# A change to a kernel

A Trainium2 kernel in raw Bass. Each change is traced through the code before it is run; then its result is given, and at the end why.

## The inputs

From the reference program:

~~~python
D_MODEL = 1024
BATCH = 1
SEQ = 512
DEPTH = 2
D_MIX = D_MODEL
N_MIXERS = 4
GROUP_WIDTH = D_MIX // N_MIXERS
N_GROUP_HEADS = 4
HEAD_DIM = GROUP_WIDTH // N_GROUP_HEADS
N_IN_SLICES = 10
D_IN = N_IN_SLICES * GROUP_WIDTH
LRU_CONV = 4
LRU_C = 8.0
HGRN_CHUNK = 64
POOL_WINDOWS = (2, 4, 8, 16)
SCONV_WIDTH = 3
D_FF = 2816
N_EXPERTS = 8
TOP_K = 2
D_FF_EXPERT = 3584
ROW_BLOCK = 128
NORM_EPS = 1e-6
HEAD_NORM_EPS = 1e-5
N_DENSE = (DEPTH + 1) // 2
N_MOE = DEPTH // 2
kernel_name = 'hybrid_lru_hgrn2_pool_sconv_moe'
F32 = jnp.float32
_drawn_inputs = setup_inputs
def setup_inputs(seed: int = 0) -> dict:
    key = jax.random.key(seed)
    ks = jax.random.split(key, 32)
    def nrm(k, shape, fan_in):
        return jax.random.normal(k, shape, F32) * (fan_in ** -0.5)
    u = jax.random.uniform(ks[9], (DEPTH, GROUP_WIDTH), F32, minval=0.9, maxval=0.999)
    a0 = u ** (1.0 / LRU_C)
    lru_lambda = jnp.log(a0) - jnp.log1p(-a0)
    return {
        'x': jax.random.normal(ks[0], (BATCH, SEQ, D_MODEL), F32),
        'w_in': nrm(ks[1], (DEPTH, D_MODEL, D_IN), D_MODEL),
        'w_out': nrm(ks[2], (DEPTH, D_MIX, D_MODEL), D_MIX),
        'lru_conv_w': nrm(ks[3], (DEPTH, LRU_CONV, GROUP_WIDTH), LRU_CONV),
        'lru_conv_b': 0.01 * jax.random.normal(ks[4], (DEPTH, GROUP_WIDTH), F32),
        'lru_w_a': nrm(ks[5], (DEPTH, N_GROUP_HEADS, HEAD_DIM, HEAD_DIM), HEAD_DIM),
        'lru_b_a': 0.01 * jax.random.normal(ks[6], (DEPTH, GROUP_WIDTH), F32),
        'lru_w_x': nrm(ks[7], (DEPTH, N_GROUP_HEADS, HEAD_DIM, HEAD_DIM), HEAD_DIM),
        'lru_b_x': 0.01 * jax.random.normal(ks[8], (DEPTH, GROUP_WIDTH), F32),
        'lru_lambda': lru_lambda,
        'hgrn_lower_bounds': 0.1 * jax.random.normal(ks[10], (DEPTH, GROUP_WIDTH), F32),
        'hgrn_norm_g': 1.0 + 0.02 * jax.random.normal(ks[11], (DEPTH, HEAD_DIM), F32),
        'pool_w': nrm(ks[12], (DEPTH, len(POOL_WINDOWS), HEAD_DIM, HEAD_DIM), HEAD_DIM),
        'pool_scale': 1.0 + 0.1 * jax.random.normal(ks[13], (DEPTH, GROUP_WIDTH), F32),
        'sconv_w': nrm(ks[14], (DEPTH, SCONV_WIDTH, GROUP_WIDTH), SCONV_WIDTH),
        'norm_mix_g': 1.0 + 0.02 * jax.random.normal(ks[15], (DEPTH, D_MODEL), F32),
        'norm_ffn_g': 1.0 + 0.02 * jax.random.normal(ks[16], (DEPTH, D_MODEL), F32),
        'ffn_w_gate': nrm(ks[17], (N_DENSE, D_MODEL, D_FF), D_MODEL),
        'ffn_w_up': nrm(ks[18], (N_DENSE, D_MODEL, D_FF), D_MODEL),
        'ffn_w_down': nrm(ks[19], (N_DENSE, D_FF, D_MODEL), D_FF),
        'moe_w_router': nrm(ks[20], (N_MOE, D_MODEL, N_EXPERTS), D_MODEL),
        'moe_w1': nrm(ks[21], (N_MOE, N_EXPERTS, D_MODEL, D_FF_EXPERT), D_MODEL),
        'moe_w3': nrm(ks[22], (N_MOE, N_EXPERTS, D_MODEL, D_FF_EXPERT), D_MODEL),
        'moe_w2': nrm(ks[23], (N_MOE, N_EXPERTS, D_FF_EXPERT, D_MODEL), D_FF_EXPERT),
        'final_norm_g': 1.0 + 0.02 * jax.random.normal(ks[24], (D_MODEL,), F32),
    }
def setup_inputs(seed=0):
    import zlib
    import numpy as np
    out = dict(_drawn_inputs(seed))
    spreads = {}
    factors = {'lru_b_a': 46.381,
     'lru_b_x': 50.467,
     'hgrn_lower_bounds': 4.547,
     'hgrn_norm_g': 3.12,
     'final_norm_g': 8.139}
    for name, (base, spread) in spreads.items():
        noise = np.random.default_rng([zlib.crc32(name.encode()), seed]).standard_normal(out[name].shape)
        drawn = base * np.exp(spread * noise) if base else spread * noise
        out[name] = __import__('jax').numpy.asarray(drawn.astype(out[name].dtype))
    for name, factor in factors.items():
        out[name] = (out[name] * factor).astype(out[name].dtype)
    return out
~~~

## The kernel

This version passes the check below. Parts that the changes do not touch are left out, as marked.

~~~python
from contextlib import ExitStack
import numpy as np
import concourse.bass as bass
from concourse import mybir
F32 = mybir.dt.float32
F32R = mybir.dt.float32r
I32 = mybir.dt.int32
U32 = mybir.dt.uint32
U8 = mybir.dt.uint8
ALU = mybir.AluOpType
ACT = mybir.ActivationFunctionType
AX = mybir.AxisListType
P = 128
D = 1024
KT = D // P
T = 512
NT = T // P
DEPTH = 2
GW = 256
CT = GW // P
# ... lines 21 to 23 left out
NE = 8
# ... lines 25 to 27 left out
PIECE = 2048
A_X, A_G, Q, FG, V, O_G, PL, SB, SC, SX = range(10)
ORDER = [FG, Q, V, A_X, O_G, A_G, SC, SX, SB, PL]
N_IN = len(ORDER)
N_OUT = D // GW
# ... lines 33 to 35 left out
MOE0 = LAYER1 + N_IN + N_OUT
CW = 512
EC = FE // CW
NW = P + 32
IP = 6 * EC
AHEAD = 4
TAIL = NW - P
MAX_BLOCKS = (2 * T + NE * (P - 1)) // P
MAX_ITEMS = MAX_BLOCKS
LEVELS = 8
# ... lines 46 to 55 left out
NPAR = _at
MC_ONES, MC_LOWER, MC_IOTA, MC_ZERO, MC_TOK, MC_N, MC_E, MC_LIMIT = 0, 128, 256, 264, 272, 276, 404, 412
MC_ROW = MC_LIMIT + NE * NT
NMC = MC_ROW + NW
class At:
# ... lines 61 to 67 stand in the diff
        def at(name, shape, dt, offset):
            return nc.alloc_sbuf_tensor_at(name, shape, dt, offset=offset)
        def size(shape, dt):
# ... lines 71 to 74 left out
        def sb(name, shape, dt=F32):
            t = at(name, shape, dt, base[0])
            base[0] += size(shape, dt)
            return t
        def sem(name):
            return ctx.enter_context(nc.semaphore(name))
        raw = sb("raw", [P, 3, PIECE])
        w_his = sb("w_hi", [P, 3, PIECE], F32R)
        w_los = sb("w_lo", [P, 3, PIECE], F32R)
        h = sb("h", [P, NT, D])
        idt = sb("idt", [P, P])
        small = sb("small", [P, 96])
        acts0 = base[0]
        act_hi = sb("act_hi", [P, KT, T], F32R)
        act_lo = sb("act_lo", [P, KT, T], F32R)
        mask = sb("mask", [P, LEVELS, P], U8)
        par = sb("par", [P, NPAR])
        state = sb("state", [P, NT, CT, HD])
        ssq, var, rstd = small[:, 0:4], small[:, 4:8], small[:, 8:12]
        coef = small[:, 12:14]
        lbs = small[:, 14:16]
        omlb = small[:, 16:18]
# ... lines 97 to 99 left out
        mix0 = base[0]
        full = [P, CT, T]
        keys = sb("keys", full)
        decay = sb("decay", full)
# ... lines 104 to 114 left out
        mult = sb("mult", full)
# ... lines 116 to 128 left out
        hid_hi = at("hid_hi", [P, 2, T], F32R, d0 + 8192)
        o = (mix0 + 7 * 4096)
        hid_lo = at("hid_lo", [P, 2, T], F32R, o)
        base[0] = acts0
# ... lines 133 to 135 left out
        gate_e, hid_e = gated[:, 0:CW], gated[:, 4 * NW:4 * NW + CW]
        gate_n, hid_n = (gated[:, i * 4 * NW:(i + 1) * 4 * NW].rearrange("p (f t) -> p f t", f=4) for i in range(2))
        assert base[0] <= mix0
# ... lines 139 to 150 stand in the diff
        wr_lo = at("wr_lo", [P, KT, NE], F32R, yturned0 + 4864)
        pick = at("pick", [P, NT, NW], F32, base[0])
        ht_flat = sb("ht", [P, 2 * 4 * NW], F32R)
# ... lines 154 to 169 stand in the diff
        piece_early = [sem(f"piece_early{i}") for i in range(6)]
        piece_late = [sem(f"piece_late{i}") for i in range(6)]
        w_hi_done = sem("w_hi_done")
        w_hi_half = sem("w_hi_half")
        w_lo_done = sem("w_lo_done")
# ... lines 175 to 188 left out
        h_ready = sem("h_ready")
# ... lines 190 to 258 left out
        idx_zeroed = sem("idx_zeroed")
# ... lines 260 to 262 left out
        xg_loaded = [sem(f"xg_loaded{i}") for i in range(2)]
        xt_tr = sem("xt_tr")
# ... lines 265 to 272 left out
        gain_loaded = sem("gain_loaded")
# ... lines 274 to 282 left out
        item_out = sem("item_out")
        y_stored = sem("y_stored")
        yacc_free = sem("yacc_free")
        mult_zeroed = sem("mult_zeroed")
# ... lines 287 to 292 stand in the diff
        def f32(ap):
            return ap.bitcast(F32)
        def pcol(name, i):
# ... lines 296 to 317 left out
        block = ctx.enter_context(nc.Block())
        @block.sync
        def _(sp):
            for i in range(NT):
                sp.dma_start(h[:, i, :], x[0, i * P:(i + 1) * P, :]).then_inc(x_loaded[i], 16)
                if i == 1:
                    sp.dma_start(grow, norm_rows[0].partition_broadcast(P)).then_inc(grow_first, 16)
            def load(n, src, k=KT):
                if n >= 3:
                    sp.wait_ge(w_lo_done, n - 2)
# ... lines 328 to 330 left out
            for layer in range(DEPTH):
# ... lines 332 to 341 left out
                if layer == 0:
                    with sp.Fori(0, DC) as c:
                        for j in range(3):
                            n = DENSE0 + j
                            sp.wait_ge(w_lo_done, c * 3 + (n - 2))
# ... lines 347 to 355 left out
            def expert(n, e, first=False):
                def load_piece(p, c_, which):
                    kind, half = which
                    at_, slot = n * IP + p, p_static[0] % 6
                    if first and p_static[0] < 3:
                        sp.wait_ge(w_lo_done, MOE0 + p_static[0] - 2)
                    elif first and p_static[0] == 3:
                        sp.wait_ge(logits_turned, 1)
                    else:
                        sp.wait_ge(w_lo_done, at_ + (MOE0 - 5))
# ... lines 366 to 389 left out
            n_items = sp.value_load(items[0:1, 32:33], min_val=2, max_val=MAX_ITEMS)
            with sp.Fori(1, n_items) as n:
                expert(n, sp.value_load(items[0:1, bass.ds(n, 1)], min_val=0, max_val=NE - 1))
            for j in range(AHEAD):
                sp.wait_ge(w_lo_done, n_items * IP + (MOE0 + j - 5))
                sp.sem_inc(piece_early[j], 16)
                sp.sem_inc(piece_late[j], 16)
            for i in range(NT):
                sp.wait_ge(out_rows, i + 1)
                sp.dma_start(out[0, i * P:(i + 1) * P, :], yacc[:, i % 2, :]).then_inc(out_stored[i % 2], 16)
            for i in range(2):
                sp.wait_ge(out_stored[i], 32)
        @block.gpsimd
        def _(pool):
            pool.dma_start(idt[:, :], ident).then_inc(const_loaded, 16)
            pool.wait_ge(raw_loaded[0], 16)
            pool.dma_start(par[:, :], params[0]).then_inc(par_loaded, 16)
            pool.dma_start(igate.rearrange("p c (l t) -> p (c l) t", t=P), masks).then_inc(masks_loaded, 16)
# ... lines 408 to 414 stand in the diff
            pool.dma_start(par[:, :], params[1]).then_inc(par_loaded, 16)
            pool.memset(mult[:, :, :], 0.0).then_inc(mult_zeroed, 1)
            pool.wait_ge(mult_zeroed, 1)
# ... lines 418 to 423 stand in the diff
            pool.dma_start(grow, norm_rows[3].partition_broadcast(P)).then_inc(grow_loaded, 16)
            pool.wait_ge(w_used, MOE0)
            pool.dma_start(mcon[:, :], moe_const).then_inc(moe_const_loaded, 16)
            pool.dma_start(wr[:, :, :], w_router[0].rearrange("(k p) e -> p k e", p=P)) \
                .then_inc(moe_const_loaded, 16)
            for i in range(NT):
                pool.wait_ge(rows_done, 12 + i + 1)
                pool.dma_start(hn_dram[i * P:(i + 1) * P, :], rows_of(3, i)).then_inc(hn_stored[i % 2], 16)
            pool.wait_ge(slots_ready, 1)
            pool.wait_ge(idx_zeroed, 16)
            for i in range(NT):
                for j in range(2):
                    pool.indirect_dma_start(
                        idx_dram, bass.IndirectOffsetOnAxis(ap=slots[:, i, j:j + 1], axis=0),
                        tokens[:, i:i + 1], None).then_inc(scattered, 16)
            pool.wait_ge(scattered, 16 * 2 * NT)
            by_block = idx_dram.rearrange("(m p) o -> p (m o)", p=P)
            pool.dma_start(idx[:, :], by_block, allow_slow_non_contiguous=True).then_inc(idx_loaded, 16)
# ... lines 442 to 448 stand in the diff
                n_rows = (P, TAIL)[b]
                pool.tensor_copy(col[0:n_rows, b:b + 1], idx[0:n_rows, bass.ds(block + b, 1)]).then_inc(col_ready, 1)
                pool.wait_ge(col_ready, n * 2 + (b + 1))
                pool.nop(nofuse=True)
# ... lines 453 to 459 stand in the diff
                for b in range(2):
                    pool.wait_ge(xt_tr, n * 2 + (b + 1))
                    gather(n, block, b)
                block = pool.value_load(items[0:1, bass.ds(n + 16, 1)], min_val=0, max_val=MAX_BLOCKS - 1)
                pool.wait_ge(item_out, n * 4 + 8)
                pool.nop(nofuse=True)
                pool.dma_start(y_dram[bass.ds(block * P, P), :], yacc[:, 0, :]).then_inc(y_stored, 16)
# ... lines 467 to 483 stand in the diff
                pe.matmul(o_, lhi, rhi, start=start, stop=False)
                pe.matmul(o_, lhi, rlo, start=False, stop=False)
                return pe.matmul(o_, llo, rhi, start=False, stop=stop)
            def whi(n, k=KT):
                return w_his[:, n % 3, :].rearrange("p (k n) -> p k n", k=k)
            def wlo(n, k=KT):
                return w_los[:, n % 3, :].rearrange("p (k n) -> p k n", k=k)
# ... lines 491 to 493 left out
            def norm_transposes(m):
                for i in range(NT):
# ... lines 496 to 498 left out
                    for k in range(KT):
                        if i == 0 and k >= 4 and m % 2:
                            pe.wait_ge(h_ready, 4 * (m // 2) + k - 3)
# ... lines 502 to 506 left out
            def project(layer, i):
                s, n = ORDER[i], layer * LAYER1 + i
                pe.wait_ge(*((w_lo_done, n + 1) if n else (first_lo, 1)))
                for u in range(2):
# ... lines 511 to 519 left out
                    else:
                        for k in range(KT):
                            if i == 0 and u == 0:
                                pe.wait_ge(in_lo, (2 * layer) * KT + k + 1)
                                if n == 0 and k == KT // 2:
                                    pe.wait_ge(w_lo_done, 1)
# ... lines 526 to 572 left out
            def hgrn_tail(layer):
                first = layer * LAYER1 + N_IN
                pe.wait_ge(pl_read, 2 * (layer + 1))
                pe.wait_ge(w_lo_done, first + 1)
# ... lines 577 to 586 left out
                pe.wait_ge(w_lo_done, first + 2)
# ... lines 588 to 751 left out
            def item_one(n):
# ... lines 753 to 774 left out
                pe.sem_inc(gate_ps, EC)
                pe.sem_inc(up_ps, EC)
                pe.sem_inc(yt_tr, 2)
            def pairs_of(t):
                return t.rearrange("p (a t) -> p a t", a=2)
            def turned_up(kind, f, p, c_at):
                bank = 4 * kind + f
                for k in range(KT):
                    hi_ = slot_hi[(p + k // 4) % 6].rearrange("p (k n) -> p k n", k=4)
                    lo_ = slot_lo[(p + k // 4) % 6].rearrange("p (k n) -> p k n", k=4)
                    if f == 0 and k % 4 == 0:
                        pe.wait_ge(w_lo_done, c_at + (MOE0 + p + k // 4 + 1))
# ... lines 787 to 790 left out
                if f == 1:
                    last.then_inc((gate_ps, up_ps)[kind], 1)
                elif f == 3:
                    last.then_inc(w_used, 2)
            def turned_down(d, p, c_at):
                bank = (4 + d) % 8
                for f in range(4):
                    if d == 0 and f % 2 == 0:
                        pe.wait_ge(w_lo_done, c_at + (MOE0 + p + f // 2 + 1))
# ... lines 800 to 809 left out
            def item_turned(n):
                pe.wait_ge(xt_lo_done, n * 2 + 2)
                for kind in range(2):
                    if kind:
                        pe.wait_ge(item_out, n * 4 + 4)
# ... lines 815 to 848 left out
                pe.sem_inc(t_done, 2 * EC)
            spin(ps[:, 7, 0:P], 13)
            pe.wait_ge(pick_ready, 1)
            for k in range(KT):
# ... lines 853 to 855 left out
                if k in (5, KT - 1):
                    last.then_inc(xt_tr, 1)
# ... lines 858 to 860 left out
            n_items = pe.value_load(items[0:1, 32:33], min_val=2, max_val=MAX_ITEMS)
            pe.reg_load(turned_next, items[0:1, 48:49])
            with pe.Fori(0, n_items) as n:
                with pe.If(pe.snap(turned_next, min_val=0, max_val=1) > 0):
# ... lines 865 to 870 stand in the diff
            def link(ins):
                chain[0] += 1
                ins.then_inc(act_chain, 1)
                act.wait_ge(act_chain, chain[0])
            def round_piece(n):
# ... lines 876 to 878 left out
                act.activation(w_his[:, n % 3, :], raw[:, n % 3, :], ACT.Copy).then_inc(w_hi_done, 1)
            act.wait_ge(tables_ready, 1)
            act.activation(var[:, 0:1], var[:, 0:1], ACT.Sqrt)
            def norm(m):
                junk = xs[1].rearrange("p c t -> p (c t)") if m < 4 else gated[:, 0:D]
                for i in range(NT):
# ... lines 885 to 888 left out
                    else:
                        act.wait_ge(h_ready, 4 * (m // 2) + i + 1)
# ... lines 891 to 894 left out
                    act.activation(var[:, i:i + 1], var[:, i:i + 1], ACT.Sqrt).then_inc(sd_done, 1)
            def norm_evac(m):
                act.wait_ge(tr_done, 4 * (m + 1))
                for k in range(KT):
# ... lines 899 to 902 left out
                    act.activation(act_hi[:, k, :], ps[:, k, :], ACT.Copy).then_inc(in_hi, 1)
# ... lines 904 to 910 left out
            def mixers(layer):
                first = layer * LAYER1
                norm(2 * layer)
                if layer == 0:
                    act.wait_ge(raw_first, 16)
                    act.activation(w_his[:, 0, 0:PIECE // 2], raw[:, 0, 0:PIECE // 2], ACT.Copy).then_inc(first_hi, 1)
# ... lines 917 to 928 left out
                for i in range(1, N_IN):
# ... lines 930 to 946 left out
                    if i == 8:
                        act.wait_ge(m2_ready, layer + 1)
                        act.activation(mult[:, :, :], mult[:, :, :], ACT.Sqrt, scale=-1.0).then_inc(mult_ready, 1)
# ... lines 950 to 967 left out
                for r, (k, src) in enumerate(((6, scv), (0, mult))):
                    act.wait_ge(y_ready, 3 * layer + r + 1)
                    act.activation(act_hi[:, k:k + 2, :], src[:, :, :], ACT.Copy).then_inc(y_hi, 1)
# ... lines 971 to 974 left out
                act.activation(xflat[:, 512:768], ps[:, 5, 0:256], ACT.Copy).then_inc(klt_ready, 1)
# ... lines 976 to 1028 left out
            def turned_rows(b, n):
                act.wait_ge(xt_tr, n * 2 + (b + 1))
# ... lines 1031 to 1034 left out
                act.activation(xt[:, :, 0, b * P:b * P + (P, TAIL)[b]], x_, ACT.Copy).then_inc(xt_hi_done, 1)
            def picked_rows(j):
                act.wait_ge(xt_tr, j + 1)
# ... lines 1038 to 1041 left out
                else:
                    act.activation(xt[:, 6:8, 0, :], ps[:, 2, 0:2 * NW].rearrange("p (k t) -> p k t", t=NW),
                                   ACT.Copy).then_inc(xt_hi_done, 1)
            def gate_turned(q, pair):
                b = 2 * pair
                act.activation(gate_n[:, b:b + 2, :], ps[:, b:b + 2, 0:NW], ACT.Copy).then_inc(ga_ready, 1)
# ... lines 1048 to 1051 left out
            def hidden_turned(q, at_, p):
                act.wait_ge(he_ready, q * 2 + 2)
                act.wait_ge(w_used, at_.pieces + (MOE0 + p))
                act.activation(ht_n[:, :, 0, :], hid_n, ACT.Copy).then_inc(ht_hi_done, 2)
# ... lines 1056 to 1058 left out
            act.activation(rt[:, 9, 4:8], rt[:, 9, 4:8], ACT.Exp).then_inc(par_act, 1)
# ... lines 1060 to 1065 left out
            n_items = act.value_load(items[0:1, 32:33], min_val=2, max_val=MAX_ITEMS)
            def item_one(n):
# ... lines 1068 to 1071 left out
                act.wait_ge(w_used, start_.pieces + (MOE0 + 2))
# ... lines 1073 to 1075 left out
                with act.Fori(0, EC - 1) as c:
# ... lines 1077 to 1080 left out
                    act.wait_ge(w_used, at_.pieces + (MOE0 + 6))
# ... lines 1082 to 1089 left out
            def item_turned(n):
# ... lines 1091 to 1096 left out
                act.wait_ge(w_used, start_.pieces + (MOE0 + 2))
# ... lines 1098 to 1103 left out
                with act.Fori(0, EC - 1) as c:
# ... lines 1105 to 1109 left out
                    act.wait_ge(w_used, at_.pieces + (MOE0 + 6))
# ... lines 1111 to 1120 left out
                act.wait_ge(yacc_free, n * 2 + 2)
                for half in range(2):
                    act.wait_ge(yt_tr, n * 2 + (half + 1))
                    o_ = slice(half * 512, (half + 1) * 512)
                    act.activation(yacc[:, 0, o_], ps[:, 4 + half, :], ACT.Copy).then_inc(item_out, 1)
                    act.activation(yacc[0:TAIL, 1, o_], ps[0:TAIL, 6 + half, :], ACT.Copy).then_inc(item_out, 1)
            with act.Fori(0, n_items) as n:
                turned_form = act.value_load(items[0:1, bass.ds(n + 48, 1)], min_val=0, max_val=1)
                with act.If(turned_form > 0):
# ... lines 1130 to 1135 stand in the diff
            chain = [0]
            def link(ins):
                chain[0] += 1
                ins.then_inc(dve_chain, 1)
                dve.wait_ge(dve_chain, chain[0])
            def rest_piece(n):
                dve.wait_ge(w_hi_done, n + 1)
                dve.tensor_tensor(w_los[:, n % 3, :], raw[:, n % 3, :], f32(w_his[:, n % 3, :]), ALU.subtract) \
                    .then_inc(w_lo_done, 1)
            dve.memset(var[:, :], 1.0).then_inc(tables_ready, 1)
# ... lines 1146 to 1148 left out
            def norm_var(m, i):
                dve.wait_ge(ssq_done, 4 * m + i + 1)
                dve.tensor_scalar(var[:, i:i + 1], ssq[:, i:i + 1], 1.0 / D, EPS, ALU.mult, ALU.add) \
                    .then_inc(var_done, 1)
            def norm_row(m, i):
                dve.wait_ge(sd_done, 4 * m + i + 1)
                link(dve.reciprocal(rstd[:, i:i + 1], var[:, i:i + 1]))
                if i == 0:
                    if m < 4:
                        dve.wait_ge(*((grow_loaded, 16 * m) if m else (grow_first, 16)))
                    else:
                        dve.wait_ge(gain_loaded, 16)
                if m < 4:
                    if i >= 2 and m < 3:
                        dve.wait_ge(tr_done, 4 * m + i - 1)
                    dve.scalar_tensor_tensor(rows_of(m, i), h[:, i, :], rstd[:, i:i + 1], grow,
                                             ALU.mult, ALU.mult).then_inc(rows_done, 1)
                else:
                    if i >= 2:
                        dve.wait_ge(out_stored[i % 2], 16)
                    dve.scalar_tensor_tensor(yacc[:, i % 2, :], h[:, i, :], rstd[:, i:i + 1], growf[:, :],
                                             ALU.mult, ALU.mult).then_inc(out_rows, 1)
# ... lines 1171 to 1173 left out
            def norm_evac(m):
                for k in range(KT):
                    if m == 0 and k == KT // 2:
                        dve.wait_ge(w_hi_done, 1)
                        dve.tensor_tensor(w_los[:, 0, PIECE // 2:PIECE], raw[:, 0, PIECE // 2:PIECE],
                                          f32(w_his[:, 0, PIECE // 2:PIECE]), ALU.subtract).then_inc(w_lo_done, 1)
# ... lines 1180 to 1185 left out
            def coefficients(layer):
# ... lines 1187 to 1195 left out
                dve.tensor_tensor(tmp[:, 4:6], lb1, tmp[:, 8:10], ALU.subtract).then_inc(par_dve, 1)
# ... lines 1197 to 1224 left out
            def level_exponents(layer, lv):
# ... lines 1226 to 1230 left out
                dve.tensor_tensor(e_right, right, mid, ALU.subtract).then_inc(ex_ready, 1)
# ... lines 1232 to 1253 left out
            def mixers(layer):
                first = layer * LAYER1
                if layer == 0:
                    norm(0)
                    dve.wait_ge(first_hi, 1)
                    dve.tensor_tensor(w_los[:, 0, 0:PIECE // 2], raw[:, 0, 0:PIECE // 2],
                                      f32(w_his[:, 0, 0:PIECE // 2]), ALU.subtract).then_inc(first_lo, 1)
# ... lines 1261 to 1283 left out
                for i in range(1, N_IN):
# ... lines 1285 to 1294 left out
                    if i == 8:
                        dve.wait_ge(xs_ready, LEVELS * (layer + 1))
                        last = decay[:, :, :].rearrange("p c (n t) -> p (c n) t", t=P)
                        dve.tensor_tensor(ex[1].rearrange("p c (n t) -> p (c n) t", t=P),
                                          last[:, :, P - 1:P].broadcast_to([P, CT * NT, P]), last,
                                          ALU.subtract).then_inc(gl_ready, 1)
                    if i < 9:
                        rest_piece(first + i + 2)
                    if i == 4:
                        dve.wait_ge(dve_chain, chain[0])
                        for ct in range(CT):
                            link(dve.tensor_scalar(x_in[:, ct, :], lru_in[:, ct, 3:3 + T], pcol("conv_w", 6 + ct),
                                                   pcol("conv_b", ct), ALU.mult, ALU.add))
                            for j in (2, 1, 0):
                                ins = dve.scalar_tensor_tensor(
                                    x_in[:, ct, :], lru_in[:, ct, j:j + T], pcol("conv_w", 2 * j + ct),
# ... lines 1311 to 1314 left out
                    if i == 6:
                        dve.wait_ge(og_ready, 2 * layer + 2)
                        g = par[:, COLS["norm_g"]:COLS["norm_g"] + GW].unsqueeze(1).broadcast_to([P, NT, GW])
# ... lines 1318 to 1324 stand in the diff
                            .then_inc(m2_ready, 1)
                        link(dve.tensor_tensor(igate[:, :, :], igate[:, :, :], x_in, ALU.mult))
                        for ct in range(CT):
                            link(dve.tensor_scalar(scv[:, ct, :], sxv[:, ct, 2:2 + T], pcol("sconv_w", 4 + ct),
                                                   None, ALU.mult))
                            for j in (1, 0):
                                link(dve.scalar_tensor_tensor(
                                    scv[:, ct, :], sxv[:, ct, j:j + T], pcol("sconv_w", 2 * j + ct),
# ... lines 1333 to 1354 left out
                    elif s == SB:
# ... lines 1356 to 1359 left out
                        dve.sem_inc(y_ready, 1)
                        dve.sem_inc(y_ready, 1)
# ... lines 1362 to 1435 left out
                for half in range(2):
                    s_ = slice(half * 512, (half + 1) * 512)
# ... lines 1438 to 1529 left out
            dve.tensor_tensor(rt[:, CH, :], rt[:, OH1, :], rt[:, OH2, :], ALU.add).then_inc(route_ready, 1)
            dve.tensor_tensor(rt[:, 9, 4:8], m2, m1, ALU.subtract).then_inc(route_ready, 1)
            slot_hi = [w_his[:, (MOE0 + j) % 3, :] for j in range(3)] + [w_hi2[:, j, :] for j in range(3)]
            slot_lo = [w_los[:, (MOE0 + j) % 3, :] for j in range(3)] + [w_lo2[:, j, :] for j in range(3)]
            def rest_ahead(p, at_):
# ... lines 1535 to 1539 left out
                dve.tensor_tensor(slot_lo[p % 6][:, half:PIECE], raw6(p)[:, half:PIECE],
                                  f32(slot_hi[p % 6][:, half:PIECE]), ALU.subtract).then_inc(w_lo_done, 1)
            def picked_rows(j):
# ... lines 1543 to 1548 left out
                else:
                    dve.tensor_tensor(xt[:, 6:8, 1, :], ps[:, 2, 0:2 * NW].rearrange("p (k t) -> p k t", t=NW),
                                      f32(xt[:, 6:8, 0, :]), ALU.subtract).then_inc(xt_lo_done, 1)
            rest_ahead(0, None)
            dve.wait_ge(rank_done, 1)
            cnt, blocks, blocks_to, first_block = (rt[:, 13, 8 * i:8 * i + 8] for i in range(4))
# ... lines 1555 to 1573 left out
            dve.tensor_copy(tokens[:, :], mcon[:, MC_TOK:MC_TOK + NT]).then_inc(slots_ready, 1)
# ... lines 1575 to 1603 left out
            link(dve.tensor_copy(items[0:1, 32:33], items_to[:, NE - 1:NE]))
            dve.tensor_copy(items[0:1, 0:32], rt[0:1, 18, :]).then_inc(items_ready, 1)
# ... lines 1606 to 1609 left out
            rest_ahead(3, None)
            dve.wait_ge(par_act, DEPTH + 1)
            g1, g2 = rt[:, 12, 0:4], rt[:, 12, 4:8]
# ... lines 1613 to 1618 stand in the diff
                    .then_inc(he_ready, step)
            def turned(b, q, step):
                dve.wait_ge(ht_hi_done, q * 2 + (b + 1))
                dve.tensor_tensor(ht[:, :, 1, :], ps[:, 4, :].rearrange("p (f t) -> p f t", t=P),
                                  f32(ht[:, :, 0, :]), ALU.subtract) \
                    .then_inc(ht_lo_done, step)
            def turned_rows(b, n):
# ... lines 1626 to 1631 left out
                dve.tensor_tensor(xt[:, :, 1, t_], x_, f32(xt[:, :, 0, t_]), ALU.subtract).then_inc(xt_lo_done, 1)
            def add(b, half, step):
                bank = ((5, 6), (7, 5))[b][half]
                s_ = slice(half * 512, (half + 1) * 512)
                dve.tensor_tensor(yacc[:, b, s_], yacc[:, b, s_], ps[:, bank, :], ALU.add).then_inc(y_added, step)
# ... lines 1637 to 1660 left out
            dve.sem_inc(y_added, 4)
            dve.sem_inc(item_out, 4)
            n_items = dve.value_load(items[0:1, 32:33], min_val=2, max_val=MAX_ITEMS)
            def rows_complete(q):
                dve.wait_ge(y_added, q * 4 + 8)
                dve.sem_inc(item_out, 4)
                dve.sem_inc(gs_ready, 2 * EC)
                dve.sem_inc(us_ready, 2 * EC)
                dve.sem_inc(uv_ready, 2 * EC)
                dve.sem_inc(ga_ready, 2 * EC)
                dve.sem_inc(ya_ready, 4 * EC)
            def item_one(n):
                for p in range(4, 8):
                    rest_ahead(p, n * IP)
                dve.wait_ge(w_used, n * IP + (MOE0 + 4))
                hidden(0, n * EC, 2)
                with dve.Fori(0, EC - 1) as c:
# ... lines 1678 to 1683 left out
                    dve.wait_ge(w_used, at_ + (MOE0 + 8))
# ... lines 1685 to 1687 left out
                    dve.wait_ge(yacc_free, n * 2 + 2)
                    dve.wait_ge(y_ps, q * 3 + 3)
                    add(0, 0, 2)
                    dve.wait_ge(w_used, at_ + (MOE0 + 10))
# ... lines 1692 to 1700 left out
                dve.wait_ge(w_used, at_ + (MOE0 + 6))
                add(0, 1, 2)
                rows_complete(q)
            def item_turned(n):
# ... lines 1705 to 1712 left out
                dve.wait_ge(w_used, n * IP + (MOE0 + 4))
                hidden_turned(n * EC, 1)
                rest_turned(n * EC)
                with dve.Fori(0, EC - 1) as c:
# ... lines 1717 to 1725 left out
                    dve.wait_ge(w_used, at_ + (MOE0 + 8))
                    hidden_turned(q + 1, 1)
                    rest_ahead(12, at_)
                    dve.wait_ge(yacc_free, n * 2 + 2)
# ... lines 1730 to 1734 left out
                    dve.wait_ge(w_used, at_ + (MOE0 + 10))
# ... lines 1736 to 1745 left out
                dve.wait_ge(w_used, at_ + (MOE0 + 6))
                add_turned(q, 3)
                rest_ahead(9, at_)
            with dve.Fori(0, n_items) as n:
                turned_form = dve.value_load(items[0:1, bass.ds(n + 48, 1)], min_val=0, max_val=1)
                with dve.If(turned_form > 0):
# ... lines 1752 to 1776 stand in the diff
        return v.reshape(-1, P).T
    packed = []
    for layer in range(DEPTH):
        par = np.zeros((P, NPAR), np.float32)
# ... lines 1781 to 1802 left out
    masks = np.zeros((P, LEVELS, P), np.float32)
# ... lines 1804 to 1806 left out
        half = 1 << (lv - 1)
        masks[:, lv] = (s // (2 * half) == t // (2 * half)) & (s // half % 2 == 0) & (t // half % 2 == 1)
    mc = np.zeros((P, NMC), np.float32)
    mc[:, MC_ONES:MC_ONES + P] = 1
    mc[:, MC_LOWER:MC_LOWER + P] = s < t
    mc[:, MC_IOTA:MC_IOTA + NE] = np.arange(NE) - NE
    mc[:, MC_TOK:MC_TOK + NT] = s + P * np.arange(NT)
    mc[:, MC_N:MC_N + 128] = np.arange(128) // NE
    mc[:, MC_E:MC_E + NE] = np.arange(NE)
    limits = np.tile(P * np.arange(NT), (NE, 1))
    limits[0, 0] = -1
    mc[:, MC_LIMIT:MC_LIMIT + NE * NT] = limits.reshape(-1)
    mc[:, MC_ROW:MC_ROW + NW] = np.arange(NW)
# ... lines 1820 to 1826 stand in the diff
    from concourse.bass_utils import run_bass_kernel_spmd as _run
    nc = _bacc.Bacc("TRN2", target_bir_lowering=False, num_devices=1)
    arrays, args = {}, []
    for name, a in lay_out(inputs).items():
        a = np.ascontiguousarray(a)
        arrays[f"in_{name}_dram"] = a
        args.append(nc.dram_tensor(f"in_{name}_dram", a.shape, mybir.dt.from_np(a.dtype), kind="ExternalInput").ap())
    args.append(nc.dram_tensor("out_0_dram", (1, T, D), F32, kind="ExternalOutput").ap())
# ... lines 1835 to 1837 left out
~~~

## The check

Each version is built for the chip and then run in the instruction-level simulator with its race detector on. The run must end, and the outputs must be finite and agree with the reference within bounds. A version can fail by a data race, a semaphore race, a deadlock, NaN or inf, wrong values, a read of memory that it has not written, or a refusal by the build. The simulator fills memory that was never written with NaN and refuses most reads of bytes that still belong to an earlier tile.

## Change 1, to the kernel above

~~~diff
--- before.py
+++ after.py
@@ -61,7 +61,7 @@
     def __init__(self, pieces, rounds):
         self.pieces, self.rounds = pieces, rounds
 def build(nc, x, w_in, w_out, w_gate, w_up, w_down, w_router, w1, w3, w2, norm_rows, params, ident,
-          masks, moe_const, zeros, out):
+          masks, moe_const, no_token, token_row, out):
     ctx = ExitStack()
     with ctx:
         base = [(nc.sbuf_base + 63) // 64 * 64]
@@ -139,12 +139,16 @@
         base[0] = mix0
         w_hi2 = sb("w_hi2", [P, 3, PIECE], F32R)
         w_lo2 = sb("w_lo2", [P, 3, PIECE], F32R)
-        comb = [at(f"comb{i}", [P, D], F32, mix0 + i * 4096) for i in range(8)]
         yacc = sb("yacc", [P, 2, D])
+        xg0 = base[0]
         xg = [sb(f"xg{i}", [P, D]) for i in range(2)]
         yturned0 = base[0]
         yturned = sb("yturned", [P, KT, NW])
-        growf = yturned.rearrange("p k n -> p (k n)")[:, 0:D]
+        assert 2 * T <= D
+        chosen = at("chosen", [P, 2, T], F32R, xg0)
+        growf = xg[1]
+        last_hi = [w_his[:, b, 0:D] for b in range(2)]
+        last_lo = [w_los[:, b, 0:D] for b in range(2)]
         fold = at("fold", [P, CW], F32, yturned0)
         rtw = at("rtw", [1, 5, 128], F32, yturned0 + 2048)
         wr_hi = at("wr_hi", [P, KT, NE], F32R, yturned0 + 4608)
@@ -154,16 +158,18 @@
         ht = ht_flat[:, 0:2 * CW].rearrange("p (f a t) -> p f a t", f=4, a=2)
         ht_n = ht_flat.rearrange("p (f a t) -> p f a t", f=4, a=2)
         mcon = sb("mcon", [P, NMC])
+        token_at = mcon[:, 0:T]
         wr = sb("wr", [P, KT, NE])
         idx = sb("idx", [P, MAX_BLOCKS + 1], U32)
         col = sb("col", [P, 2], U32)
+        colf = sb("colf", [P, 2])
         slots = sb("slots", [P, NT, 2], U32)
         tokens = sb("tokens", [P, NT], U32)
         items = sb("items", [1, 64], I32)
         rt = sb("rt", [P, 20, NT * NE])
         assert base[0] <= nc.sbuf_usable_end
         ps = ctx.enter_context(nc.psum_tensor("ps", [P, 8, 512], F32))
-        hn_dram = nc.dram_tensor("hn_rows", (T, D), F32, kind="Internal").ap()
+        hn_dram = nc.dram_tensor("hn_rows", (T + 1, D), F32, kind="Internal").ap()
         y_dram = nc.dram_tensor("y_rows", ((MAX_BLOCKS + 1) * P, D), F32, kind="Internal").ap()
         idx_dram = nc.dram_tensor("row_tokens", ((MAX_BLOCKS + 1) * P, 1), U32, kind="Internal").ap()
         raw_loaded = [sem(f"raw_loaded{i}") for i in range(3)]
@@ -287,6 +293,15 @@
         y_zeroed = sem("y_zeroed")
         comb_loaded = [sem(f"comb_loaded{i}") for i in range(8)]
         out_rows = sem("out_rows")
+        token_rows = sem("token_rows")
+        chosen_ready = sem("chosen_ready")
+        gates_final = sem("gates_final")
+        early_added = sem("early_added")
+        early_scaled = sem("early_scaled")
+        tail_ready = sem("tail_ready")
+        last_hi_done = sem("last_hi_done")
+        last_lo_done = sem("last_lo_done")
+        spread_done = sem("spread_done")
         out_stored = [sem(f"out_stored{i}") for i in range(2)]
         read_done = {FG: e_ready, Q: qf_ready, V: v_ready, A_X: ax_read, O_G: og_ready, A_G: ag_ready,
                      "gate": gates_ready, SC: sc_ready, SX: sx_read, SB: sb_read, PL: pl_read}
@@ -408,7 +423,7 @@
             pool.wait_ge(masks_loaded, 16)
             pool.tensor_copy(mask[:, :, :], igate.rearrange("p c (l t) -> p (c l) t", t=P)) \
                 .then_inc(mask_ready, 1)
-            pool.dma_start(idx_dram, zeros).then_inc(idx_zeroed, 16)
+            pool.dma_start(idx_dram, no_token).then_inc(idx_zeroed, 16)
             pool.wait_ge(ds_done, 1)
             pool.dma_start(grow, norm_rows[1].partition_broadcast(P)).then_inc(grow_loaded, 16)
             pool.wait_ge(w_used, DENSE0)
@@ -418,6 +433,7 @@
             pool.dma_start(y_dram.rearrange("(m p) d -> p m d", p=P),
                            mult.rearrange("p c t -> p (c t)").unsqueeze(1).broadcast_to([P, MAX_BLOCKS + 1, D])) \
                 .then_inc(y_zeroed, 16)
+            pool.dma_start(hn_dram[T:T + 1, :], mult[0:1].rearrange("p c t -> p (c t)")).then_inc(y_zeroed, 16)
             pool.wait_ge(rows_done, 8)
             pool.dma_start(grow, norm_rows[2].partition_broadcast(P)).then_inc(grow_loaded, 16)
             pool.wait_ge(ds_done, 2)
@@ -442,7 +458,7 @@
             pool.wait_ge(idx_loaded, 16)
             for i in range(2):
                 pool.wait_ge(hn_stored[i], 32)
-            pool.wait_ge(y_zeroed, 16)
+            pool.wait_ge(y_zeroed, 32)
             pool.wait_ge(items_ready, 1)
             n_items = pool.value_load(items[0:1, 32:33], min_val=2, max_val=MAX_ITEMS)
             def gather(n, block, b):
@@ -453,7 +469,7 @@
                 pool.indirect_dma_start(xg[b][0:n_rows, :], None, hn_dram,
                                         bass.IndirectOffsetOnAxis(ap=col[0:n_rows, b:b + 1], axis=0)) \
                     .then_inc(xg_loaded[b], 16)
-            with pool.Fori(0, n_items) as n:
+            with pool.Fori(0, n_items - 1) as n:
                 pool.memset(yacc[:, :, :], 0.0).then_inc(yacc_free, 1)
                 pool.memset(yturned[:, :, :], 0.0).then_inc(yacc_free, 1)
                 block = pool.value_load(items[0:1, bass.ds(n + 17, 1)], min_val=0, max_val=MAX_BLOCKS - 1)
@@ -467,17 +483,42 @@
                 pool.dma_start(y_dram[bass.ds(block * P + P, TAIL), :], yacc[0:TAIL, 1, :]).then_inc(y_stored, 16)
                 pool.wait_ge(y_stored, n * 32 + 32)
                 pool.nop(nofuse=True)
-            pool.wait_ge(w_lo_done, n_items * IP + (MOE0 + AHEAD))
+            pool.memset(yacc[:, :, :], 0.0).then_inc(yacc_free, 1)
+            pool.memset(yturned[:, :, :], 0.0).then_inc(yacc_free, 1)
+            block = pool.value_load(items[0:1, bass.ds(n_items + 15, 1)], min_val=0, max_val=MAX_BLOCKS - 1)
+            pool.dma_start(token_at[:, :], token_row.partition_broadcast(P)).then_inc(token_rows, 16)
             for b in range(2):
-                pool.wait_ge(xg_loaded[b], n_items * 16)
+                pool.tensor_copy(colf[:, b:b + 1], idx[:, bass.ds(block + b, 1)]).then_inc(chosen_ready, 1)
+            pool.wait_ge(chosen_ready, 2)
+            pool.wait_ge(token_rows, 16)
+            pool.wait_ge(xt_tr, n_items * 2)
+            pool.wait_ge(gates_final, 1)
             pool.nop(nofuse=True)
             for i in range(NT):
                 for j in range(2):
-                    pool.indirect_dma_start(comb[2 * i + j][:, :], None, y_dram,
+                    if i:
+                        pool.wait_ge(early_added, 2 * (i - 1) + j + 1)
+                        pool.nop(nofuse=True)
+                    pool.indirect_dma_start(xg[j][:, :], None, y_dram,
                                             bass.IndirectOffsetOnAxis(ap=slots[:, i, j:j + 1], axis=0)) \
                         .then_inc(comb_loaded[2 * i + j], 16)
-                if i == 0:
-                    pool.dma_start(growf[:, :], norm_rows[4].partition_broadcast(P)).then_inc(gain_loaded, 16)
+                for j in range(2):
+                    pool.wait_ge(comb_loaded[2 * i + j], 16)
+                    if j:
+                        pool.wait_ge(early_added, 2 * i + 1)
+                    pool.tensor_scalar(xg[j][:, :], xg[j][:, :], rt[:, 12, 4 * j + i:4 * j + i + 1], None, ALU.mult) \
+                        .then_inc(early_scaled, 1)
+                    pool.wait_ge(early_scaled, 2 * i + j + 1)
+                    pool.tensor_tensor(h[:, i, :], xg[j][:, :], h[:, i, :], ALU.add).then_inc(early_added, 1)
+            pool.wait_ge(early_added, 2 * NT)
+            for b in range(2):
+                pool.tensor_scalar(chosen[:, b, :], token_at[:, :], colf[:, b:b + 1], None, ALU.is_equal) \
+                    .then_inc(chosen_ready, 1)
+            pool.dma_start(growf[:, :], norm_rows[4].partition_broadcast(P)).then_inc(gain_loaded, 16)
+            pool.wait_ge(gain_loaded, 16)
+            pool.wait_ge(chosen_ready, 4)
+            for b in range(2):
+                pool.dma_start(token_at[0:1, b * 8:b * 8 + 8], token_row[:, 0:8]).then_inc(xg_loaded[b], 16)
         @block.tensor
         def _(pe):
             def mm3(o_, lhi, llo, rhi, rlo, start, stop):
@@ -865,6 +906,25 @@
                     item_turned(n)
                 with pe.Else():
                     item_one(n)
+            pe.wait_ge(chosen_ready, 4)
+            pe.wait_ge(tail_ready, 1)
+            for i in range(NT):
+                to = slice(i * P, (i + 1) * P)
+                for half in range(2):
+                    s_ = slice(half * 512, (half + 1) * 512)
+                    if i == 0:
+                        pe.wait_ge(last_lo_done, half + 1)
+                    pe.matmul(ps[:, 2 * i + half, :], chosen[:, 0, to], last_hi[0][:, s_], start=True, stop=False)
+                    pe.matmul(ps[:, 2 * i + half, :], chosen[:, 0, to], last_lo[0][:, s_], start=False, stop=False)
+                for half in range(2):
+                    s_ = slice(half * 512, (half + 1) * 512)
+                    if i == 0 and half == 0:
+                        pe.wait_ge(last_lo_done, 3)
+                    pe.matmul(ps[:, 2 * i + half, :], chosen[0:TAIL, 1, to], last_hi[1][0:TAIL, s_],
+                              start=False, stop=False)
+                    last = pe.matmul(ps[:, 2 * i + half, :], chosen[0:TAIL, 1, to], last_lo[1][0:TAIL, s_],
+                                     start=False, stop=True)
+                last.then_inc(spread_done, 1)
         @block.scalar
         def _(act):
             chain = [0]
@@ -1130,6 +1190,12 @@
                     item_turned(n)
                 with act.Else():
                     item_one(n)
+            act.wait_ge(tail_ready, 1)
+            for half in range(2):
+                s_ = slice(half * 512, (half + 1) * 512)
+                act.activation(last_hi[0][:, s_], yacc[:, 0, s_], ACT.Copy).then_inc(last_hi_done, 1)
+            act.activation(last_hi[1][0:TAIL, :], yacc[0:TAIL, 1, :], ACT.Copy).then_inc(last_hi_done, 1)
+            act.activation(var[:, 0:1], var[:, 0:1], ACT.Sqrt)
             norm(4)
         @block.vector
         def _(dve):
@@ -1318,7 +1384,7 @@
                         link(dve.tensor_tensor(ogate[:, :, :], ogate[:, :, :], g, ALU.mult))
                     if i == 8:
                         if layer:
-                            dve.wait_ge(y_zeroed, 16)
+                            dve.wait_ge(y_zeroed, 32)
                         dve.wait_ge(ta_ready, 4 * (layer + 1))
                         link(dve.tensor_tensor(mult[:, :, :], r_gate, r_gate, ALU.mult))
                         dve.scalar_tensor_tensor(mult[:, :, :], mult[:, :, :], 1.0, tanh_l, ALU.add, ALU.mult) \
@@ -1613,6 +1679,15 @@
             link(dve.tensor_scalar(rt[:, 12, 8:12], rt[:, 9, 4:8], 1.0, None, ALU.add))
             link(dve.reciprocal(g1, rt[:, 12, 8:12]))
             link(dve.tensor_tensor(g2, rt[:, 9, 4:8], g1, ALU.mult))
+            starts, last_start, in_last = rt[:, 15, 8:16], rt[:, 15, 16:17], rt[:, 15, 20:24]
+            g_last = rt[:, 12, 16:20]
+            link(dve.scalar_tensor_tensor(starts, blocks, 0.0, first_block, ALU.is_gt, ALU.mult))
+            link(dve.tensor_reduce(last_start, starts, AX.X, ALU.max))
+            link(dve.tensor_scalar(last_start, last_start, float(P), None, ALU.mult))
+            link(dve.tensor_scalar(in_last, rt[:, 16, 0:4], last_start, None, ALU.is_ge))
+            link(dve.tensor_tensor(g_last, g1, g2, ALU.subtract))
+            link(dve.tensor_tensor(g_last, g_last, in_last, ALU.mult))
+            dve.tensor_tensor(g_last, g_last, g2, ALU.add).then_inc(gates_final, 1)
             def hidden(b, q, step):
                 dve.wait_ge(se_ready, q * 2 + (b + 1))
                 dve.tensor_tensor(hid_e, gate_e, ps[:, 2 * b + 1, :], ALU.mult) \
@@ -1752,25 +1827,29 @@
                     item_turned(n)
                 with dve.Else():
                     item_one(n)
-            def combine(i, j):
-                dve.wait_ge(comb_loaded[2 * i + j], 16)
-                ins = dve.scalar_tensor_tensor(h[:, i, :], comb[2 * i + j][:, :], (g1, g2)[j][:, i:i + 1], h[:, i, :],
-                                               ALU.mult, ALU.add)
-                if j:
-                    ins.then_inc(h_ready, 1)
-                else:
-                    link(ins)
-            for i in range(NT + 1):
-                if i < NT:
-                    combine(i, 0)
-                if i:
-                    norm_var(4, i - 1)
-                if i < NT:
-                    combine(i, 1)
-                if i:
-                    norm_row(4, i - 1)
+            dve.wait_ge(item_out, n_items * 4 + 4)
+            dve.sem_inc(tail_ready, 1)
+            for half in range(2):
+                s_ = slice(half * 512, (half + 1) * 512)
+                dve.wait_ge(last_hi_done, half + 1)
+                dve.tensor_tensor(last_lo[0][:, s_], yacc[:, 0, s_], f32(last_hi[0][:, s_]), ALU.subtract) \
+                    .then_inc(last_lo_done, 1)
+            dve.wait_ge(last_hi_done, 3)
+            dve.tensor_tensor(last_lo[1][0:TAIL, :], yacc[0:TAIL, 1, :], f32(last_hi[1][0:TAIL, :]), ALU.subtract) \
+                .then_inc(last_lo_done, 1)
+            dve.wait_ge(early_added, 2 * NT)
+            def spread(i):
+                dve.wait_ge(spread_done, i + 1)
+                dve.scalar_tensor_tensor(h[:, i, :], ps[:, 2 * i:2 * i + 2, :].rearrange("p a d -> p (a d)"),
+                                         g_last[:, i:i + 1], h[:, i, :], ALU.mult, ALU.add).then_inc(h_ready, 1)
+            spread(0)
+            for i in range(NT):
+                if i < NT - 1:
+                    spread(i + 1)
+                norm_var(4, i)
+                norm_row(4, i)
 _INS = ["x", "w_in", "w_out", "ffn_w_gate", "ffn_w_up", "ffn_w_down", "moe_w_router", "moe_w1",
-        "moe_w3", "moe_w2", "norm_rows", "params", "ident", "masks", "moe_const", "zeros"]
+        "moe_w3", "moe_w2", "norm_rows", "params", "ident", "masks", "moe_const", "no_token", "token_row"]
 def lay_out(inputs):
     a = {k: np.ascontiguousarray(v) for k, v in inputs.items()}
     def cols(v):
@@ -1820,7 +1899,8 @@
     norm_rows = np.stack([a["norm_mix_g"][0], a["norm_ffn_g"][0], a["norm_mix_g"][1], a["norm_ffn_g"][1],
                           a["final_norm_g"]])
     a.update(norm_rows=norm_rows, params=np.stack(packed), ident=np.eye(P, dtype=np.float32), masks=masks,
-             moe_const=mc, zeros=np.zeros(((MAX_BLOCKS + 1) * P, 1), np.uint32))
+             moe_const=mc, no_token=np.full(((MAX_BLOCKS + 1) * P, 1), T, np.uint32),
+             token_row=np.arange(T, dtype=np.float32)[None, :])
     return {k: a[k] for k in _INS}
 def kernel(**inputs):
     import concourse.bacc as _bacc
~~~

### Trace

1. Hunks in order.
- Arguments: `zeros` becomes `no_token` (filled with 512), and `token_row` (0..511) is new.
- Aliases: `comb` is removed. `chosen` lies on `xg[0]`, `growf` is `xg[1]`, `last_hi`/`last_lo` lie on `w_his`/`w_los` slots 0 and 1, and `token_at` is `mcon[:, 0:512]`. `colf` is new, and `hn_dram` gains row 512.
- Nine semaphores are added.
- Pool: a second `y_zeroed` DMA, a loop of `n_items - 1` trips, early combines, `chosen`, and two closing `xg_loaded` DMAs.
- PE: one-hot matmuls into all eight banks. ACT: `last_hi` and a Sqrt warm-up.
- DVE: `y_zeroed` 32, `g_last`, `last_lo`, `spread`. Host: the new arrays.

2. `hn_dram[T:T+1]` takes `mult[0:1]` flattened, 2*512 = 1024 elements, which matches D. Both zero DMAs follow `mult_zeroed`. Pool and DVE each wait for `y_zeroed` 32, the full total of two DMAs. DVE overwrites `mult` only after that wait. An unused slot now holds 512, and row 512 exists and is zero.

3. Is the last item's input and accumulator prepared? Take n_items = 8. Pool trips are n = 0..6. Trip n gathers rows for item n+1, so item 7's rows arrive in trip 6. The last item needs `yacc_free` n*2+2 = 16. Seven trips give 14 and the two memsets after the loop give 16. With n_items = 2, one trip gives 2 and the memsets give 4, the value required.

4. Block of the last item: trip n reads `items[n+16]` for its own block. For n = n_items-1 that is `n_items + 15`, as written. The index range is 17..30, inside 64.

5. Does the last block's region of `y_dram` stay zero? Trip n_items-2 also stores `yacc[0:TAIL, 1]` into the next block, and the last item no longer overwrites it. If those 32 rows held another expert's result, the early gather would add garbage. `item_one` on DVE shows `add(0, 0, 2)` and `add(0, 1, 2)`, both with b = 0, so half 1 of `yacc` keeps Pool's zeros. Only `item_turned` writes `yacc[0:TAIL, 1, :]`. The choice of form is in left-out lines, but a 160-row form beside a 128-row form fits a tail owned by the same expert. A single form therefore stores zeros there, and early gathers of the last item's slots return zero. The hidden rule for `items[48+n]` is not proved.

6. Gate selection: `starts` is `first_block` where `blocks > 0`. Its maximum times 128 is the start of the last nonempty expert. A token picks an expert once, so first slot >= that start selects g1, otherwise g2. A last expert with two items also works, because `chosen` matches only the last item's rows. `rt[:, 16, 0:4]` must hold the first-choice slots, and its producer is left out. The chain is linked throughout, and `gates_final` fires on its last operation, after g1 and g2.

7. `xg` reuse: Pool waits for `xt_tr` n_items*2. The initial picks give 2 and each item adds two, so 16 for n_items = 8 means item 7's rows have been transposed. Gathers for i >= 1 wait for `early_added` 2(i-1)+j+1. At i = 1, j = 0 that is 1, and j = 1 needs 2. At i = 3 the values are 5 and 6. The scale of j = 1 waits for 2i+1, which orders the two adds into `h[:, i]`. Each tensor_tensor waits for its scale through `early_scaled`. The last stored trip waited for all its `y_stored`, so the gathers see landed data.

8. Can the last item hang on `xg_loaded`? The old loop gave n_items increments per buffer. Now n_items-1 gathers plus one small DMA give the same 16*n_items. Pool needs nothing from PE's last item before those DMAs: `xt_tr` comes from the earlier item, and `gates_final`, `token_rows`, `chosen_ready` and `early_added` do not depend on it. No cycle appears. The dummy reads of `chosen` and `growf` follow `chosen_ready` 4 and `gain_loaded`.

9. `token_at` overwrites constants, including part of MC_ROW (444..603). Their visible users are routing and the pick setup, all before the loops. Pool writes after item 0's `item_out`, which follows them. No printed loop line reads `mcon`. NMC = 444+160 = 604 covers 512 columns. The closing DMAs write 16 of its columns after `chosen_ready` 4, when both comparisons have completed.

10. `chosen` is 2*512*4 = 4096 bytes, exactly `xg[0]`. It is written after `early_added` 8. Pool works SBUF to SBUF, and `colf` is a [P,1] scalar. Indices to 512 are exact in fp32. The Trainium skill does not say whether Pool takes `is_equal` with an fp32r output. In block+1 past the end, the indices are 512 and match nothing.

11. `last_hi` over weight slots: IP = 42 is a multiple of 6, so the four ahead pieces occupy slots 0..3. ACT's own rounding precedes its `last_hi` writes. The old PE readers had finished, since rounding waits for `w_used`. DVE's reads in `rest_ahead` for slots 0..2 precede the work that leads to the final `item_out`. `rest_ahead(9)` uses slot 3, which is `w_hi2`, untouched by the copy. `tail_ready` follows `item_out` n_items*4+4: initial 4 plus 4 per item, 36 for eight.

12. PSUM: could PE overwrite a bank still being read? The first matmul waits for `last_lo_done` 1, which follows ACT's `last_hi` and DVE's tail, both behind the last item's reads in their FIFO queues. Each bank starts once with `start=True` and fills 512 columns. The K = 32 pair accumulates with start False. `spread(i)` reads banks 2i and 2i+1 after `spread_done` i+1, while PE writes other banks. It has one PSUM input, and `h` is guarded by `early_added` 8.

13. Norm 4: `h_ready` continues from 8 to 9..12. DVE does spread(0), spread(1), then var 0, so ACT can advance. The Sqrt warm-up on `var` precedes ACT's `ssq_done` and therefore DVE's write of `var`. `norm_row` overwrites `yacc` after `last_hi_done` 3 and DVE's own subtractions, and `growf` has its `gain_loaded` wait.

14. Space: `comb` was an alias and `colf` adds 8 bytes before padding. No total can be formed, nor a count of semaphores.

15. No fault follows from the printed lines. The riskiest access is the early gather from the last item's unwritten block. It is closed by zeroed `y_dram` and by `item_one` adding only b = 0. Residual risk lies in the hidden slot layout and in Pool's fp32r comparison. The forecast is that the version passes.

Verdict before the run: it passes the check (chance of passing: 77 in 100).

### Result

The version passed the check. It also gave the right result on a Trainium2 chip.

## Why change 1 passed

A near version read memory that it had not written, or went out of bounds:

~~~text
RuntimeError: Attempt to read data for sbuf tensor xt_83 (id: 40) accessed memory that's potentially conflicting with
  - chosen_91 (line 69, 
~~~

From that version to this one:

~~~diff
--- before.py
+++ after.py
@@ -89,5 +89,4 @@
         act_lo = sb("act_lo", [P, KT, T], F32R)
         mask = sb("mask", [P, LEVELS, P], U8)
-        par0 = base[0]
         par = sb("par", [P, NPAR])
         state = sb("state", [P, NT, CT, HD])
@@ -142,9 +141,10 @@
         w_lo2 = sb("w_lo2", [P, 3, PIECE], F32R)
         yacc = sb("yacc", [P, 2, D])
+        xg0 = base[0]
         xg = [sb(f"xg{i}", [P, D]) for i in range(2)]
         yturned0 = base[0]
         yturned = sb("yturned", [P, KT, NW])
-        assert 2 * T <= NPAR
-        chosen = at("chosen", [P, 2, T], F32R, par0)
+        assert 2 * T <= D
+        chosen = at("chosen", [P, 2, T], F32R, xg0)
         growf = xg[1]
         last_hi = [w_his[:, b, 0:D] for b in range(2)]
@@ -492,7 +492,4 @@
             pool.wait_ge(chosen_ready, 2)
             pool.wait_ge(token_rows, 16)
-            for b in range(2):
-                pool.tensor_scalar(chosen[:, b, :], token_at[:, :], colf[:, b:b + 1], None, ALU.is_equal) \
-                    .then_inc(chosen_ready, 1)
             pool.wait_ge(xt_tr, n_items * 2)
             pool.wait_ge(gates_final, 1)
@@ -515,8 +512,12 @@
                     pool.tensor_tensor(h[:, i, :], xg[j][:, :], h[:, i, :], ALU.add).then_inc(early_added, 1)
             pool.wait_ge(early_added, 2 * NT)
+            for b in range(2):
+                pool.tensor_scalar(chosen[:, b, :], token_at[:, :], colf[:, b:b + 1], None, ALU.is_equal) \
+                    .then_inc(chosen_ready, 1)
             pool.dma_start(growf[:, :], norm_rows[4].partition_broadcast(P)).then_inc(gain_loaded, 16)
             pool.wait_ge(gain_loaded, 16)
+            pool.wait_ge(chosen_ready, 4)
             for b in range(2):
-                pool.sem_inc(xg_loaded[b], 16)
+                pool.dma_start(token_at[0:1, b * 8:b * 8 + 8], token_row[:, 0:8]).then_inc(xg_loaded[b], 16)
         @block.tensor
         def _(pe):
~~~

The most exposed new access is the write of `chosen`, a tensor laid over bytes that another tensor uses. Here `chosen` is `at("chosen", [P, 2, T], F32R, xg0)`: 2*512*4 = 4096 bytes, exactly `xg[0]`.

Two waits free those bytes first. `pool.wait_ge(xt_tr, n_items * 2)` says that the last item's gathered rows have been transposed, and `pool.wait_ge(early_added, 2 * NT)` says that all eight early combines are done with `xg`. Only then does Pool run `is_equal`. `pool.wait_ge(chosen_ready, 4)` holds back the closing `xg_loaded` increments, and PE waits for the same count before its one-hot matmuls.

The near version put `chosen` at `par0` and compared before the `xt_tr` wait. Its message names a read of `xt_83` that conflicts with `chosen_91`, so the two share bytes. The layout line of `xt` is left out. The reader is likely a PE matmul of an item still running. Waiting on `xt_tr` would not have sufficed there: at `n_items * 2` it counts the transposes that feed the last item, not that item's later reads of `xt`.

The deciding rule comes from the check and the message: most reads, under the older name, of bytes taken by a newer tensor are refused. The move to `xg0` removes the overlap with `xt`.

The trace in hindsight. The forecast was right. Steps 7, 8 and 10 decided it: `xt_tr` at 16 for eight items, `early_added` at 8, and `chosen` exactly as large as `xg[0]`. The final step ranked the early `y_dram` gather as riskiest, while the near version broke on the placement of `chosen`; the trace never asked why `xg0` is a safe home compared with the `xt` region.

Step 5 inferred the choice of item form, step 6 the contents of `rt[:, 16, 0:4]`, and step 11 the slot rounding waits, all from left-out lines. The pass and the chip run settle, for these inputs, Pool's `is_equal` with an fp32r output, the gate selection, and the space and semaphore counts left open in steps 10 and 14.

To carry over. When a change lays a new tensor over old bytes near the end of a pipelined loop, list every tensor on those bytes and match each one's last reader to a wait before the first write. A semaphore that counts the transposes feeding an item does not say that the item's own matmuls have finished reading.
